# A change to a kernel

A Trainium2 kernel in Tile. Each change is traced through the code before it is run; then its result is given, and at the end why.

## The inputs

From the reference program:

~~~python
D_MODEL = 2048
BATCH = 1
SEQ = 512
DEPTH = 1
MIX_WIDTH = D_MODEL
GROUP_WIDTH = MIX_WIDTH // 2
ML_HEADS = 4
ML_HEAD_DIM = GROUP_WIDTH // ML_HEADS
RET_HEADS = 4
RET_HEAD_DIM = GROUP_WIDTH // RET_HEADS
SB_HEADS = 16
SB_HEAD_DIM = D_MODEL // SB_HEADS
CHUNK = 128
Q_BLOCK = 128
CONV_WIDTH = 4
FFN_HIDDEN = -(-8 * D_MODEL // (3 * 256)) * 256
IN0_WIDTH = 8 * GROUP_WIDTH + 2 * ML_HEADS
ROPE_BASE = 10000.0
EPS = 1e-6
kernel_name = "hybrid_mlstm_retention_stickbreaking_block"
_drawn_inputs = setup_inputs
def setup_inputs(seed: int = 0) -> dict:
    key = jax.random.key(seed)
    ks = jax.random.split(key, 24)
    f32 = jnp.float32
    dense = lambda k, fi, fo: jax.random.normal(k, (fi, fo), f32) * (fi ** -0.5)
    gain = lambda k, n: 1.0 + 0.02 * jax.random.normal(k, (n,), f32)
    b_gates0 = jnp.concatenate([
        0.1 * jax.random.normal(ks[3], (ML_HEADS,), f32),
        jnp.linspace(3.0, 6.0, ML_HEADS, dtype=f32) + 0.1 * jax.random.normal(ks[4], (ML_HEADS,), f32),
    ])
    return {
        "x": jax.random.normal(ks[0], (BATCH, SEQ, D_MODEL), f32),
        "norm_mix0": gain(ks[1], D_MODEL),
        "w_in0": dense(ks[2], D_MODEL, IN0_WIDTH),
        "b_gates0": b_gates0,
        "w_conv0": jax.random.normal(ks[5], (CONV_WIDTH, 2 * GROUP_WIDTH), f32) * (CONV_WIDTH ** -0.5),
        "g_ml0": gain(ks[6], GROUP_WIDTH),
        "g_ret0": gain(ks[7], GROUP_WIDTH),
        "w_out0": dense(ks[8], MIX_WIDTH, D_MODEL),
        "norm_ffn0": gain(ks[9], D_MODEL),
        "w_gu0": dense(ks[10], D_MODEL, 2 * FFN_HIDDEN),
        "w_down0": dense(ks[11], FFN_HIDDEN, D_MODEL),
        "norm_mix1": gain(ks[12], D_MODEL),
        "w_qkv1": dense(ks[13], D_MODEL, 3 * D_MODEL),
        "w_out1": dense(ks[14], D_MODEL, D_MODEL),
        "norm_ffn1": gain(ks[15], D_MODEL),
        "w_gu1": dense(ks[16], D_MODEL, 2 * FFN_HIDDEN),
        "w_down1": dense(ks[17], FFN_HIDDEN, D_MODEL),
        "final_norm": gain(ks[18], D_MODEL),
    }
def setup_inputs(seed=0):
    import zlib
    import numpy as np
    out = dict(_drawn_inputs(seed))
    spreads = {}
    factors = {'g_ml0': 7.412, 'g_ret0': 7.071, 'norm_ffn0': 4.227, 'final_norm': 2.843}
    for name, (base, spread) in spreads.items():
        noise = np.random.default_rng([zlib.crc32(name.encode()), seed]).standard_normal(out[name].shape)
        drawn = base * np.exp(spread * noise) if base else spread * noise
        out[name] = __import__('jax').numpy.asarray(drawn.astype(out[name].dtype))
    for name, factor in factors.items():
        out[name] = (out[name] * factor).astype(out[name].dtype)
    return out
~~~

## The kernel

This version passes the check below. Parts that the changes do not touch are left out, as marked.

~~~python
from contextlib import ExitStack
import numpy as np
import concourse.bacc as bacc
import concourse.bass as bass
import concourse.tile as tile
from concourse import mybir
from concourse._compat import with_exitstack
from concourse.bass_utils import run_bass_kernel_spmd
from concourse.masks import make_identity
F32 = mybir.dt.float32
F32R = mybir.dt.float32r
AF = mybir.ActivationFunctionType
ALU = mybir.AluOpType
P = 128
D = 2048
T = 512
KT = D // P
GW = 1024
NH = 4
HD = 256
CH = 128
NC = T // CH
CONV = 4
WOFF = (0, 512, 896, 1152, 1280)
FF = 5632
FT = FF // P
EPS = 1e-6
MASKED = 1.0e30
# ... lines 29 to 35 stand in the diff
    wp = ctx.enter_context(tc.tile_pool(name="wp", bufs=3))
    dram = ctx.enter_context(tc.tile_pool(name="dram", bufs=1, space=bass.MemoryType.DRAM))
    rp = ctx.enter_context(tc.tile_pool(name="rp", bufs=10, side="right"))
    accs = []
    ident = const.tile([P, P], F32, name="ident")
# ... lines 41 to 47 stand in the diff
    nc.scalar.copy(warm, mhalf)
    def r4(shape, dtype=F32):
        return rp.tile(shape, dtype, name="r4")
    pairs = []
    def res(m):
        return pairs[m % 8][:, m // 8, :]
    def weight(src):
        raw = wp.tile([P, WU], F32, name="raw")
        nc.sync.dma_start(out=raw, in_=src)
        return split(raw)
    def split(raw, hi=None, lo=None):
        if hi is None:
            hi, lo = wp.tile([P, WU], F32R, name="whi"), wp.tile([P, WU], F32R, name="wlo")
        nc.scalar.copy(hi, raw)
        nc.vector.tensor_tensor(out=lo, in0=raw, in1=hi.bitcast(F32), op=ALU.subtract)
        return hi, lo
    def mm3(acc, wh, wl, xh, xl, first, last):
        nc.tensor.matmul(acc, wh, xh, start=first, stop=False)
        nc.tensor.matmul(acc, wh, xl, start=False, stop=False)
        nc.tensor.matmul(acc, wl, xh, start=False, stop=last)
    def halves(pool, t, bufs):
        hi = pool.tile([P, T], F32R, name="hi", bufs=bufs)
        lo = pool.tile([P, T], F32R, name="lo", bufs=bufs)
        nc.scalar.copy(hi, t)
# ... lines 72 to 78 stand in the diff
            for i, sq in enumerate(squares):
                nc.tensor.matmul(col[:, c:c + 1], sq[:, c * P:(c + 1) * P], ones[:, 0:1], start=(c + i == 0),
                                 stop=(c == n - 1 and i == len(squares) - 1), skip_group_check=True)
        rs = const.tile([P, n], F32, name="rs")
        nc.vector.tensor_scalar(out=rs, in0=col, scalar1=1.0 / D, scalar2=EPS, op0=ALU.mult, op1=ALU.add)
        nc.gpsimd.tensor_tensor(out=rs, in0=rs, in1=mhalf[:, 0:n], op=ALU.pow)
        diag = work([P, n, P])
        for c in range(n):
            nc.vector.tensor_scalar_mul(diag[:, c, :], ident, rs[:, c:c + 1])
        row = psp.tile([P, n * P], F32, name="aux", bufs=aux_bufs)
        nc.tensor.matmul(row, ones, diag.rearrange("p c n -> p (c n)"), start=True, stop=True)
        if not copy:
            return row, rs
        rb = const.tile([P, n * P], F32, name="rb")
        nc.scalar.copy(rb, row)
# ... lines 94 to 101 stand in the diff
            for n in range(2):
                acc = acc_tile()
                for k in range(4):
                    mm3(acc, wh[:, n, k, :], wl[:, n, k, :], parts[k][0], parts[k][1], k == 0, k == 3)
                r = res(q + 8 * n)
# ... lines 107 to 115 stand in the diff
            nc.vector.tensor_tensor(out=out[:, :, 1, :], in0=src, in1=out[:, :, 0, :].bitcast(F32), op=ALU.subtract)
        def sums(q):
            a21, a11, a22, a12 = (ts[q][:, i, :] for i in range(4))
            s = r4([P, 4, HT])
            s1, s2, s3, s4 = (s[:, i, :] for i in range(4))
            nc.vector.tensor_sub(s1, a21, a22)
# ... lines 122 to 155 stand in the diff
                ks = slice(k * P, (k + 1) * P)
                last = k == KT // 2 - 1
                small = (acc[:, 0, :], wl[:, ks], cbs[k][:, c, 0, :])
                if last:
                    nc.tensor.matmul(*small, start=False, stop=False, skip_group_check=not first)
                nc.tensor.matmul(acc, wh[:, ks], cbs[k][:, c, :, :], start=(first and k == 0), stop=last,
                                 skip_group_check=not first)
                if not last:
                    nc.tensor.matmul(*small, start=False, stop=False, skip_group_check=not first)
        def block(i, s, raw):
            nc.sync.dma_start(out=raw, in_=src[i, s])
            return raw
        def added(x, y):
            t = r4([P, WU])
            nc.vector.tensor_add(t, x, y)
            return t
        b11 = block(0, 0, wp.tile([P, WU], F32, name="raw"))
        b21 = block(0, 1, r4([P, WU]) if j == 1 else wp.tile([P, WU], F32, name="raw"))
        b12 = block(1, 0, r4([P, WU]))
        b22 = block(1, 1, r4([P, WU]))
        a, b, c = (psp.tile([P, 2, HT], F32, name=n) for n in ("a", "b", "c"))
        one = ep.tile([P, 2, 2, HT], F32, name="e4")
        two = ep.tile([P, 2, 2, HT], F32, name="e4")
        wa, wb = split(b11), split(b21)
        last = KT // 2 - 1 if j == 0 else KT // 2
        product(a, wa, A11, True, range(last))
        product(b, wb, A12, True, range(last))
        product(a, wa, A11, True, range(last, KT // 2))
# ... lines 184 to 189 stand in the diff
        product(a, split(t2), S2, False)
        nc.scalar.copy(two[:, 1], a)
        t4 = added(t2, b21)
        product(c, split(q1), S1, True)
        nc.scalar.copy(two[:, 0], c)
        t3 = added(b12, b22)
        if between is not None:
            between()
        product(a, split(t3), S3, False)
        nc.vector.tensor_sub(two[:, 0], two[:, 0], a)
        product(c, split(b22), S4, False)
# ... lines 201 to 229 stand in the diff
            rv = raw.rearrange("p (k c) -> p k c", c=P)
            ks = slice(s * KT // 2, (s + 1) * KT // 2)
            for i in range(2):
                nc.gpsimd.tensor_copy(rv[:, :, 32 * i:32 * i + NH], gw[:, ks, i * NH:(i + 1) * NH])
            both = ep.tile([P, KT // 2, P], F32R, name="e4")
            nc.scalar.copy(both, rv)
# ... lines 236 to 274 stand in the diff
                nc.sync.dma_start(out=pd[n, :, e, :].rearrange("p (h t) -> p h t", h=2), in_=t)
            def done(one, two):
                x, y = one[:, :, 0, :], two[:, :, 0, :]
                if kind in (4, 5):
                    cos, sin = by_half(cst[:, 0, :]), by_half(cst[:, 1, :])
# ... lines 280 to 287 left out
                elif kind not in (2, 6):
                    for t in (x, y):
                        nc.vector.tensor_mul(t, t, norm[0])
                        if kind in (3, 7):
                            nc.scalar.activation(t, t, AF.Sigmoid if kind == 3 else AF.Silu)
# ... lines 293 to 375 stand in the diff
            vt = load(n)
            v = hp.tile([P, NC, HD + 1], F32, name="v", bufs=2)
            nc.gpsimd.memset(v[:, :, HD:HD + 1], 1.0)
            for e in range(2):
                tp = psh.tile([P, T], F32, name="tp", bufs=2)
                for i in range(NC):
                    nc.tensor.transpose(out=tp[:, i * CH:(i + 1) * CH], in_=vt[:, e, i * CH:(i + 1) * CH], identity=ident)
                for i in range(NC):
                    nc.scalar.activation(v[:, i, e * P:(e + 1) * P], tp[:, i * CH:(i + 1) * CH], AF.Copy,
# ... lines 385 to 391 stand in the diff
        def conv_silu(n, n0, name):
            x = load(n)
            z = hp.tile([P, 2, T], F32, name="z4", bufs=2)
            for e in range(2):
                wk = lambda j: wc[:, j, n0 + e:n0 + e + 1]
                nc.scalar.activation(z[:, e, :], x[:, e, :], AF.Copy, scale=wk(3))
                for j in (2, 1, 0):
                    sh = 3 - j
                    nc.vector.scalar_tensor_tensor(out=z[:, e, sh:], in0=x[:, e, 0:T - sh], scalar=wk(j),
# ... lines 401 to 408 stand in the diff
                for e in range(2):
# ... lines 410 to 417 stand in the diff
                take(j, num)
        def finish(h, hn, g0, gate, pool):
            parts = []
            for e in range(2):
                tp = psh.tile([P, T], F32, name="tp", bufs=2)
                for i in range(NC):
                    nc.tensor.transpose(out=tp[:, i * CH:(i + 1) * CH], in_=hn[:, i, e * P:(e + 1) * P], identity=ident)
                y = hp.tile([P, T], F32, name="y", tag="z", bufs=2)
                g = g0 + 2 * h + e
                nc.vector.scalar_tensor_tensor(out=y, in0=tp, scalar=gv[:, g:g + 1], in1=gate[:, e, :],
# ... lines 428 to 445 stand in the diff
                    if j < NC - 1:
                        nxt = hp.tile([P, 1], F32, name="bias", bufs=4)
# ... lines 448 to 471 stand in the diff
            ga = load(28 + h)
            dec = hp.tile([P, NC * CH], F32, name="dec", tag="dm", bufs=2)
# ... lines 474 to 515 stand in the diff
        norm = []
        def hidden(j):
            def done(gate, up):
# ... lines 519 to 574 stand in the diff
            total = ep.tile([P, 2, HT], F32, name="e4")
            def after(q):
                r = pairs[q][:, :, ts]
                sq = total if q == 0 else ep.tile([P, 2, HT], F32, name="e4")
                nc.scalar.activation(sq, r, AF.Square)
# ... lines 580 to 587 left out
                    acc = psd.tile([P, 2, HT], F32, name="mm", bufs=4)
# ... lines 589 to 599 left out
            row, _ = rms(lambda shape: ep.tile(shape, F32, name="e4"), psd, [total[:, n, :] for n in range(2)], 2, False)
# ... lines 601 to 615 left out
    mask = np.where(diff >= 0, 0.0, MASKED).astype(f)
    return dict(cs=cs, mask=mask, decay=dec.astype(f))
def _lay_out(i):
    c = np.ascontiguousarray
    def k_major(w):
        k, n = w.shape
        return w.reshape(k // P, P, n // P, P)
    def grouped(w):
# ... lines 624 to 631 stand in the diff
    return dict(
        xT=c(np.asarray(i["x"])[0].T),
        w_in=tiles.reshape(32, 2, 2, P, WU),
# ... lines 635 to 641 stand in the diff
    )
def kernel(**inputs):
    arrays = {**_lay_out(inputs), **_tables()}
    nc = bacc.Bacc("TRN2", target_bir_lowering=False, num_devices=1)
    args = {n: nc.dram_tensor(f"in_{n}", a.shape, mybir.dt.from_np(a.dtype), kind="ExternalInput").ap()
# ... lines 647 to 649 left out
        trunk(tc, outT=outT, **args)
    r = run_bass_kernel_spmd(nc, [{f"in_{n}": a for n, a in arrays.items()}], core_ids=[0])
    return np.ascontiguousarray(r.results[0]["outT"].T)[None]
~~~

## The check

Each version is built for the chip and then run in the instruction-level simulator with its race detector on. The run must end, and the outputs must be finite and agree with the reference within bounds. A version can fail by a data race, a semaphore race, a deadlock, NaN or inf, wrong values, a read of memory that it has not written, or a refusal by the build. The simulator fills memory that was never written with NaN and refuses most reads of bytes that still belong to an earlier tile. Tile gives a tile its slot at its first write; tiles of one tag take their slots in the order in which the code first writes them, while other ready work may be reordered; a deadlock over slots is found when the kernel is built.

## Change 1, to the kernel above

~~~diff
--- before.py
+++ after.py
@@ -29,7 +29,7 @@
 WU = 1024
 HT = T // 2
 @with_exitstack
-def trunk(ctx: ExitStack, tc: tile.TileContext, xT, w_in, w_gate, w_out, w_gu, w_down,
+def trunk(ctx: ExitStack, tc: tile.TileContext, xT, w_in, w_gate, w_out, w_gu, w_down, w_pairs,
           vec, b_gates, w_conv, cs, mask, decay, outT):
     nc = tc.nc
     const = ctx.enter_context(tc.tile_pool(name="const", bufs=1))
@@ -41,7 +41,8 @@
     make_identity(nc, ident)
     ones = const.tile([P, P], F32, name="ones")
     nc.vector.memset(ones, 1.0)
-    mhalf = const.tile([P, NC], F32, name="mhalf")
+    small = const.tile([P, 2 * NC], F32, name="small")
+    mhalf, bg = small[:, 0:NC], small[0:36, NC:NC + 1]
     nc.vector.memset(mhalf, -0.5)
     gv = const.tile([P, 64], F32, name="gv")
     warm = const.tile([P, NC], F32, name="warm")
@@ -72,7 +73,7 @@
         nc.vector.tensor_tensor(out=lo, in0=t, in1=hi.bitcast(F32), op=ALU.subtract)
         return hi, lo
     def acc_tile():
-        return accs[-1].tile([P, T], F32, name="mm", bufs=4)
+        return accs[-1].tile([P, T], F32, name="mm", bufs=3 if len(accs) == 1 else 4)
     def rms(work, psp, squares, n=NC, copy=True, aux_bufs=1):
         col = psp.tile([P, n], F32, name="aux", bufs=aux_bufs)
         for c in range(n):
@@ -94,8 +95,8 @@
         return rb, rs
     def repeated(row, n):
         return bass.AP(row.tensor, row.offset, [row.ap[0], [0, n], [1, T]])
-    def residual_gemm(src, parts, after=None):
-        for q in range(KT // 2):
+    def residual_gemm(src, parts, after=None, steps=range(KT // 2)):
+        for q in steps:
             wh, wl = weight(src[q])
             wh = wh.rearrange("p (n k c) -> p n k c", n=2, k=4)
             wl = wl.rearrange("p (n k c) -> p n k c", n=2, k=4)
@@ -107,9 +108,9 @@
                 nc.vector.tensor_add(r, r, acc)
             if after is not None:
                 after(q)
-    A11, A22, A12, S1, S2, S3, S4 = range(7)
-    def combinations(pool, g0, take, vector_scale=False):
-        total = const.tile([P, T], F32, name="total", tag="rb")
+    S1, S2, S3, S4, A11, A22, A12 = range(7)
+    def combinations(pool, g0, take, lag=1, first=A11):
+        total = None if g0 is None else const.tile([P, T], F32, name="total", tag="rb")
         cbs, ts = [], []
         def two(out, src):
             nc.scalar.copy(out[:, :, 0, :], src)
@@ -122,34 +123,36 @@
             nc.vector.tensor_sub(s2, s1, a11)
             nc.vector.tensor_sub(s3, a11, a21)
             nc.vector.tensor_add(s4, a12, s2)
-            two(cbs[q][:, 3:7], s)
+            two(cbs[q][:, 0:4], s)
         def combine(q, x):
-            t = r4([P, 4, HT])
-            for n in range(2):
+            t = x.rearrange("p n (h t) -> p (n h) t", h=2) if g0 is None else r4([P, 4, HT])
+            for n in range(0 if g0 is None else 2):
                 g = gv[:, g0 + q + 8 * n:g0 + q + 8 * n + 1]
                 half = t[:, 2 * n:2 * n + 2, :].rearrange("p h t -> p (h t)")
-                if vector_scale and n == 1:
+                if lag > 1 and n == 1:
                     nc.vector.tensor_scalar_mul(half, x[:, n, :], g)
                 else:
                     nc.scalar.activation(half, x[:, n, :], AF.Copy, scale=g)
             cb = pool.tile([P, 7, 2, HT], F32R, name="cb")
-            two(cb[:, 0:3], t[:, 1:4, :])
+            two(cb[:, first:7], t[:, first - 3:4, :])
             cbs.append(cb)
             ts.append(t)
-            take(q, t, two)
-            if q > 0:
-                sums(q - 1)
-            sq = r4([P, 2, T])
-            nc.scalar.activation(sq, x, AF.Square)
-            if q == 0:
-                nc.gpsimd.tensor_tensor(out=total, in0=sq[:, 0, :], in1=sq[:, 1, :], op=ALU.add)
-            else:
-                for n in range(2):
-                    nc.gpsimd.tensor_tensor(out=total, in0=total, in1=sq[:, n, :], op=ALU.add)
+            take(q)
+            if q >= lag:
+                sums(q - lag)
+            if g0 is not None:
+                sq = r4([P, 2, T])
+                nc.scalar.activation(sq, x, AF.Square)
+                if q == 0:
+                    nc.gpsimd.tensor_tensor(out=total, in0=sq[:, 0, :], in1=sq[:, 1, :], op=ALU.add)
+                else:
+                    for n in range(2):
+                        nc.gpsimd.tensor_tensor(out=total, in0=total, in1=sq[:, n, :], op=ALU.add)
             if q == KT // 2 - 1:
-                sums(q)
+                for late in range(q + 1 - lag, q + 1):
+                    sums(late)
         return total, cbs, combine
-    def strassen(j, src, cbs, ep, psp, done, between=None):
+    def strassen(j, src, cbs, ep, psp, done, between=None, ahead=None):
         def product(acc, w, c, first, ks=range(KT // 2)):
             wh, wl = w
             for k in ks:
@@ -184,6 +187,8 @@
         nc.scalar.copy(one[:, 1], a)
         product(b, wb, A12, True, range(last, KT // 2))
         yield
+        if ahead is not None:
+            ahead()
         nc.vector.tensor_add(one[:, 1], one[:, 1], b)
         q1 = added(b11, b12)
         t2 = added(q1, b22)
@@ -201,29 +206,36 @@
         nc.vector.tensor_sub(two[:, 1], c, two[:, 1])
         product(a, split(t4), A22, False)
         nc.scalar.copy(one[:, 0], a)
+        yield
         for x in (two, one):
             nc.vector.tensor_add(x[:, :, 0, :], x[:, :, 0, :], x[:, :, 1, :])
         done(one, two)
     def all_pairs(pairs_of_tiles, cbs, ep, psp, between):
-        steps = [strassen(j, src, cbs, ep, psp, done, between if j == 0 else None)
-                 for j, (src, done) in enumerate(pairs_of_tiles)]
+        steps = [strassen(j, src, cbs, ep, psp, done, between.get(j), *ahead)
+                 for j, (src, done, *ahead) in enumerate(pairs_of_tiles)]
         for step in steps[:2]:
             next(step)
-        for step in steps:
-            for _ in step:
-                pass
+        for j, step in enumerate(steps):
+            if j > 1:
+                next(step)
+            if j > 0:
+                next(steps[j - 1], None)
+            next(step)
+        next(step, None)
     def by_half(row):
         return bass.AP(row.tensor, row.offset, [row.ap[0], [HT, 2], [1, HT]])
     xq = xT.rearrange("(n q p) t -> q p n t", n=2, p=P)
     pd = dram.tile([32, P, 2, T], F32, name="pd")
-    gd = dram.tile([36, T], F32, name="gd")
+    rows = dram.tile([2, NH, T], F32, name="rows")
     with ExitStack() as proj:
         cbp = proj.enter_context(tc.tile_pool(name="cb0", bufs=KT // 2))
         ep = proj.enter_context(tc.tile_pool(name="ep0", bufs=4, side="right"))
         psp = proj.enter_context(tc.tile_pool(name="ps0", bufs=2, space=bass.MemoryType.PSUM))
-        gacc = [psp.tile([P, 2, HT], F32, name="aux") for _ in range(2)]
+        order = [24, 25, 26, 27, 16, 0, 4, 20, 8, 1, 5, 17, 2, 9, 6, 21, 3, 10, 18, 7, 28, 11, 22, 29, 30, 19, 31, 12, 23, 13, 14, 15]
+        gacc = psp.tile([P, T], F32, name="aux")
         gw = const.tile([P, KT, 2 * NH], F32, name="gw")
         bv = []
+        cols = []
         def gate_weight(s):
             raw = ep.tile([P, WU], F32, name="e4")
             nc.gpsimd.memset(raw, 0.0)
@@ -236,39 +248,98 @@
             nc.vector.tensor_tensor(out=both[:, :, 64:100], in0=rv[:, :, 0:36], in1=both[:, :, 0:36].bitcast(F32),
                                     op=ALU.subtract)
             bv.append(both)
-        def gate_products(q, t, two):
-            a21 = r4([P, 1, 2, HT], F32R)
-            two(a21, t[:, 0:1, :])
-            cb = cbs[q]
-            for s, xs in enumerate(((a21[:, 0], cb[:, A11]), (cb[:, A22], cb[:, A12]))):
-                for acc, x in zip(gacc, xs):
-                    nc.tensor.matmul(acc, bv[s][:, q, :], x, start=(q + s == 0), stop=(q == KT // 2 - 1 and s == 1))
-        total, cbs, combine = combinations(cbp, 0, gate_products, True)
+        plain = order[0:2]
+        pacc = [psp.tile([P, T], F32, name=n) for n in ("c", "c", "a", "b")]
+        wq = []
+        def products(q):
+            if q == 0:
+                for s in range(2):
+                    gate_weight(s)
+            wh, wl = (w.rearrange("p (n s c) -> p n s c", s=2, c=P) for w in wq[q])
+            for s in range(2):
+                xh, xl = (cbs[q][:, S4 + 2 * s:S4 + 2 * s + 2, i, :] for i in range(2))
+                first, last = q + s == 0, q == KT // 2 - 1 and s == 1
+                for n, acc in enumerate(pacc):
+                    mm3(acc, wh[:, n, s, :], wl[:, n, s, :], xh, xl, first, last)
+                for x in (xh, xl):
+                    nc.tensor.matmul(gacc, bv[s][:, q, :], x, start=first and x is xh, stop=last and x is xl)
+        total, cbs, combine = combinations(cbp, 0, products, 2, S4)
+        nc.sync.dma_start(out=gv, in_=vec)
         for q in range(KT // 2):
             x = r4([P, 2, T])
             nc.sync.dma_start(out=x, in_=xq[q])
+            raw = wp.tile([P, WU], F32, name="raw")
+            nc.sync.dma_start(out=raw.rearrange("p (n c) -> p n c", c=P),
+                              in_=w_in[plain[0]:plain[1] + 1, :, :, :, q * P:(q + 1) * P]
+                              .rearrange("n i s p c -> p (n i s) c"))
             if q == 0:
-                nc.sync.dma_start(out=gv, in_=vec)
                 nc.sync.dma_start(out=gw, in_=w_gate)
-                for s in range(2):
-                    gate_weight(s)
+            wq.append(split(raw))
             combine(q, x)
-        gsum = ep.tile([36, 2, 2, HT], F32, name="e4")
-        for acc, g in zip(gacc, (gsum[:, 0], gsum[:, 1])):
-            nc.scalar.copy(g, acc[64:100])
-            nc.vector.tensor_add(g, g, acc[0:36])
-        nc.vector.tensor_add(gsum[:, :, 0, :], gsum[:, :, 0, :], gsum[:, :, 1, :])
+        plain_out = [[ep.tile([P, 2, 2, HT], F32, name="e4") for _ in range(2)] for _ in plain]
+        for n, acc in enumerate(pacc):
+            nc.scalar.copy(plain_out[n // 2][n % 2][:, :, 0, :], acc.rearrange("p (h t) -> p h t", h=2))
+        gsum = r4([P, T])[0:36]
+        nc.scalar.copy(gsum, gacc[64:100])
+        nc.vector.tensor_add(gsum, gsum, gacc[0:36])
         cst = r4([P, 2, T])
         nc.sync.dma_start(out=cst, in_=cs)
+        nc.sync.dma_start(out=bg[0:NH, :], in_=b_gates[0:NH, :])
+        nc.sync.dma_start(out=bg[32:32 + NH, :], in_=b_gates[NH:2 * NH, :])
         norm = []
         def normalise():
             rb, rs = rms(r4, psp, [total], aux_bufs=2)
             norm.extend((by_half(rb), rs))
             for e in range(2):
                 nc.vector.tensor_mul(cst[:, e, :], cst[:, e, :], rb)
-            g = gsum[:, :, 0, :]
-            nc.vector.tensor_mul(g, g, by_half(rb[0:36, :]))
-            nc.sync.dma_start(out=gd.rearrange("p (h t) -> p h t", h=2), in_=g)
+            nc.vector.tensor_mul(gsum, gsum, rb[0:36, :])
+        def gates():
+            space = [r4([36, 2, T]) for _ in range(3)]
+            st = space[0][:, 0, :]
+            e, u, lg, d, f = (x[0:NH, n, :] for x, n in ((space[0], 1), (space[1], 0), (space[1], 1),
+                                                         (space[2], 0), (space[2], 1)))
+            fr, ig = gsum, gsum[0:NH, :]
+            nc.vector.tensor_scalar(out=ig, in0=ig, scalar1=bg[0:NH, :], scalar2=None, op0=ALU.add)
+            nc.vector.tensor_scalar(out=fr[32:32 + NH, :], in0=fr[32:32 + NH, :], scalar1=bg[32:32 + NH, :],
+                                    scalar2=None, op0=ALU.add)
+            nc.scalar.copy(f, fr[32:32 + NH, :])
+            nc.scalar.activation(e, f, AF.Abs)
+            nc.scalar.activation(e, e, AF.Exp, scale=-1.0)
+            nc.vector.tensor_scalar_add(u, e, 1.0)
+            nc.scalar.activation(lg, u, AF.Ln)
+            nc.vector.scalar_tensor_tensor(out=d, in0=u, scalar=-1.0, in1=e, op0=ALU.add, op1=ALU.subtract)
+            nc.vector.reciprocal(u, u)
+            nc.vector.tensor_mul(d, d, u)
+            nc.vector.tensor_sub(lg, lg, d)
+            lf = e
+            nc.vector.scalar_tensor_tensor(out=lf, in0=f, scalar=0.0, in1=lg, op0=ALU.min, op1=ALU.subtract)
+            b, c, m = f, u, lg
+            carry = const.tile([NH, NC + 1], F32, name="carry", tag="warm")
+            nc.vector.memset(carry, 0.0)
+            nc.gpsimd.memset(st, 0.0)
+            for i in range(NC):
+                s = slice(i * CH, (i + 1) * CH)
+                last = slice((i + 1) * CH - 1, (i + 1) * CH)
+                nc.vector.tensor_tensor_scan(out=b[:, s], data0=ones[0:NH, :], data1=lf[:, s], initial=0.0,
+                                             op0=ALU.mult, op1=ALU.add)
+                nc.vector.tensor_sub(c[:, s], ig[:, s], b[:, s])
+                nc.vector.tensor_tensor_scan(out=m[:, s], data0=c[:, s], data1=c[:, s],
+                                             initial=carry[:, i:i + 1], op0=ALU.max, op1=ALU.max)
+                nc.vector.tensor_add(carry[:, i + 1:i + 2], b[:, last], m[:, last])
+            nc.vector.tensor_copy(st[0:NH, :], c)
+            bm = d
+            nc.vector.tensor_add(bm, b, m)
+            nc.scalar.activation(st[32:32 + NH, :], bm, AF.Exp, scale=-1.0)
+            nc.sync.dma_start(out=rows[0], in_=m)
+            nc.sync.dma_start(out=rows[1], in_=b)
+            tp = psp.tile([P, T], F32, name="aux")
+            for i in range(NC):
+                nc.tensor.transpose(out=tp[:, i * P:i * P + 36], in_=st[:, i * CH:(i + 1) * CH],
+                                    identity=ident[0:36, 0:36])
+            cols.append(const.tile([P, NC, 2, NH], F32, name="cols", tag="gw"))
+            tv = tp.rearrange("p (i c) -> p i c", i=NC)
+            for n in range(2):
+                nc.vector.tensor_copy(cols[0][:, :, n, :], tv[:, :, 32 * n:32 * n + NH])
         def stored(n):
             kind = n // 4
             def store(e, t):
@@ -293,83 +364,25 @@
                 store(0, x)
                 store(1, y)
             return done
-        order = [24, 25, 16, 20, 26, 17, 21, 27, 18, 22, 8, 19, 23, 9, 10, 11, 0, 4, 1, 5, 2, 6, 3, 7,
-                 28, 29, 30, 31, 12, 13, 14, 15]
-        all_pairs([(w_in[n], stored(n)) for n in order], cbs, ep, psp, normalise)
-    rs = norm[1]
+        for n, out in zip(plain, plain_out):
+            stored(n)(*out)
+        all_pairs([(w_in[n], stored(n)) for n in order[2:]], cbs, ep, psp, {0: normalise})
+        gates()
+    rs, cols = norm[1], cols[0]
     held = ExitStack()
     yp = held.enter_context(tc.tile_pool(name="yp", bufs=4, side="right", reuse_waits="tile"))
     psh = held.enter_context(tc.tile_pool(name="psh", bufs=1, space=bass.MemoryType.PSUM, reuse_waits="tile"))
     accs.append(psh)
     with ExitStack() as mix:
         hp = mix.enter_context(tc.tile_pool(name="hp", bufs=1, reuse_waits="tile"))
-        bg = hp.tile([36, 1], F32, name="bg", bufs=1)
-        mask_sb = hp.tile([P, CH], F32, name="mask_sb", bufs=1)
-        wc = hp.tile([P, CONV, KT], F32, name="wc", bufs=1)
-        def load_constants():
-            nc.sync.dma_start(out=mask_sb, in_=mask)
-            nc.sync.dma_start(out=wc, in_=w_conv)
-            nc.sync.dma_start(out=bg[0:NH, :], in_=b_gates[0:NH, :])
-            nc.sync.dma_start(out=bg[32:32 + NH, :], in_=b_gates[NH:2 * NH, :])
-        rows = dram.tile([2, NH, T], F32, name="rows")
-        cols = hp.tile([P, NC, 36], F32, name="cols", bufs=1)
-        def gates():
-            row = lambda name: hp.tile([NH, T], F32, name=name, tag="gr", bufs=7)
-            fr = hp.tile([36, T], F32, name="fr", tag="gr", bufs=7)
-            nc.sync.dma_start(out=fr, in_=gd)
-            ig = row("g0")
-            nc.vector.tensor_scalar(out=ig, in0=fr[0:NH, :], scalar1=bg[0:NH, :], scalar2=None, op0=ALU.add)
-            nc.vector.tensor_scalar(out=fr[32:32 + NH, :], in0=fr[32:32 + NH, :], scalar1=bg[32:32 + NH, :],
-                                    scalar2=None, op0=ALU.add)
-            f = row("g2")
-            nc.scalar.copy(f, fr[32:32 + NH, :])
-            e = row("g3")
-            nc.scalar.activation(e, f, AF.Abs)
-            nc.scalar.activation(e, e, AF.Exp, scale=-1.0)
-            u = row("g4")
-            nc.vector.tensor_scalar_add(u, e, 1.0)
-            lg = row("g5")
-            nc.scalar.activation(lg, u, AF.Ln)
-            d = hp.tile([NH, T], F32, name="d", tag="gr", bufs=7)
-            nc.vector.scalar_tensor_tensor(out=d, in0=u, scalar=-1.0, in1=e, op0=ALU.add, op1=ALU.subtract)
-            nc.vector.reciprocal(u, u)
-            nc.vector.tensor_mul(d, d, u)
-            nc.vector.tensor_sub(lg, lg, d)
-            lf = row("g3")
-            nc.vector.scalar_tensor_tensor(out=lf, in0=f, scalar=0.0, in1=lg, op0=ALU.min, op1=ALU.subtract)
-            b = row("g2")
-            c = row("g4")
-            m = row("g5")
-            one = row("g1")
-            nc.vector.memset(one, 1.0)
-            carry = hp.tile([NH, NC + 1], F32, name="carry", bufs=1)
-            nc.vector.memset(carry, 0.0)
-            st = hp.tile([36, T], F32, name="st", tag="bc", bufs=2)
-            nc.gpsimd.memset(st, 0.0)
-            for i in range(NC):
-                s = slice(i * CH, (i + 1) * CH)
-                last = slice((i + 1) * CH - 1, (i + 1) * CH)
-                nc.vector.tensor_tensor_scan(out=b[:, s], data0=one[:, s], data1=lf[:, s], initial=0.0,
-                                             op0=ALU.mult, op1=ALU.add)
-                nc.vector.tensor_sub(c[:, s], ig[:, s], b[:, s])
-                nc.vector.tensor_tensor_scan(out=m[:, s], data0=c[:, s], data1=c[:, s],
-                                             initial=carry[:, i:i + 1], op0=ALU.max, op1=ALU.max)
-                nc.vector.tensor_add(carry[:, i + 1:i + 2], b[:, last], m[:, last])
-            nc.vector.tensor_copy(st[0:NH, :], c)
-            bm = row("g3")
-            nc.vector.tensor_add(bm, b, m)
-            nc.scalar.activation(st[32:32 + NH, :], bm, AF.Exp, scale=-1.0)
-            nc.gpsimd.dma_start(out=rows[0], in_=m)
-            nc.gpsimd.dma_start(out=rows[1], in_=b)
-            return st
-        def gate_columns(st):
-            tp = psh.tile([P, T], F32, name="aux", bufs=1)
-            for i in range(NC):
-                nc.tensor.transpose(out=tp[:, i * P:i * P + 36], in_=st[:, i * CH:(i + 1) * CH],
-                                    identity=ident[0:36, 0:36])
-            nc.vector.tensor_copy(cols, tp.rearrange("p (i c) -> p i c", i=NC)[:, :, 0:36])
-        def load(n, name="ld", bufs=4):
-            t = hp.tile([P, 2, T], F32, name=name, bufs=bufs)
+        ahead = {}
+        for n in (20, 16, 24):
+            ahead[n] = r4([P, 2, T])
+            nc.sync.dma_start(out=ahead[n], in_=pd[n])
+        def load(n):
+            if n in ahead:
+                return ahead[n]
+            t = hp.tile([P, 2, T], F32, name="ld", bufs=4)
             nc.sync.dma_start(out=t, in_=pd[n])
             return t
         def values(n):
@@ -385,7 +398,7 @@
                                          scale=rs[:, i:i + 1])
             return v
         def two_parts(t, name):
-            hi, lo = (hp.tile([P, 2, T], F32R, name=name + x, bufs=1) for x in "hl")
+            hi, lo = (hp.tile([P, 2, T], F32R, name=name + x, bufs=2) for x in "hl")
             nc.scalar.copy(hi, t)
             nc.vector.tensor_tensor(out=lo, in0=t, in1=hi.bitcast(F32), op=ALU.subtract)
             return hi, lo
@@ -401,8 +414,8 @@
                                                    in1=z[:, e, sh:], op0=ALU.mult, op1=ALU.add)
             nc.scalar.activation(z, z, AF.Silu)
             return two_parts(z, name)
-        def core(qT, kT, v, weigh, take, width):
-            w = hp.tile([P, WOFF[NC]], F32, name="w", bufs=1)
+        def scores(qT, kT, weigh):
+            w = hp.tile([P, WOFF[NC]], F32, name="w", bufs=2)
             for i in range(NC):
                 ks, l0 = slice(i * CH, (i + 1) * CH), min(i, NC - 2) * CH
                 sc = psh.tile([P, T], F32, name="tp", bufs=2)
@@ -410,8 +423,10 @@
                     mm3(sc[:, l0:T], kT[0][:, e, ks], kT[1][:, e, ks], qT[0][:, e, l0:T], qT[1][:, e, l0:T],
                         e == 0, e == 1)
                 weigh(i, w[:, WOFF[i]:WOFF[i + 1]], sc[:, i * CH:T])
+            return w
+        def sums(w, v, take, width):
             for j in range(NC):
-                num = psh.tile([P, T], F32, name="num", bufs=1)
+                num = psh.tile([P, T], F32, name="num", bufs=2)
                 for i in range(j + 1):
                     o = WOFF[i] + (j - i) * CH
                     nc.tensor.matmul(num[:, 0:width], w[:, o:o + CH], v[:, i, 0:width], start=(i == 0), stop=(i == j))
@@ -428,18 +443,18 @@
                                                op0=ALU.mult, op1=ALU.mult)
                 parts.append(halves(pool, y, 4))
             return parts
-        def mlstm_head(h, pool):
+        def mlstm_head(h, pool, out):
             kT = conv_silu(4 + h, 8 + 2 * h, "kT")
             qT = conv_silu(h, 2 * h, "qT")
             v = values(8 + h)
             ga = load(12 + h)
-            bc = hp.tile([P, 2, T], F32, name="bc", bufs=2)
+            bc = hp.tile([P, 2, T], F32, name="bc", bufs=1)
             nc.sync.dma_start(out=bc, in_=rows[:, h, :].partition_broadcast(P))
             dm = hp.tile([P, NC, CH], F32, name="dm", bufs=2)
             mb = bass.AP(mask_sb.tensor, mask_sb.offset, [mask_sb.ap[0], [0, NC], mask_sb.ap[1]])
             nc.vector.tensor_tensor(out=dm, in0=bc[:, 0, :].rearrange("p (i l) -> p i l", i=NC), in1=mb, op=ALU.add)
             def weigh(i, w, sc):
-                bias = cols[:, i, h:h + 1]
+                bias = cols[:, i, 0, h:h + 1]
                 for j in range(i, NC):
                     src = dm[:, i, :] if j == i else bc[:, 0, j * CH:(j + 1) * CH]
                     nc.scalar.activation(w[:, (j - i) * CH:(j - i + 1) * CH], src, AF.Exp, scale=-1.0, bias=bias)
@@ -448,24 +463,27 @@
                         nc.vector.tensor_add(nxt, bias, bc[:, 1, (j + 1) * CH - 1:(j + 1) * CH])
                         bias = nxt
                 nc.vector.scalar_tensor_tensor(out=w, in0=sc, scalar=HD ** -0.5, in1=w, op0=ALU.mult, op1=ALU.mult)
+            w = scores(qT, kT, weigh)
+            yield
             hn = hp.tile([P, NC, HD], F32, name="hn", bufs=2)
             rd = hp.tile([P, NC], F32, name="rd", bufs=2)
             ss = hp.tile([P, NC], F32, name="ss", bufs=2)
             def take(i, num):
                 r = rd[:, i:i + 1]
                 nc.scalar.activation(r, num[:, HD:HD + 1], AF.Abs)
-                nc.vector.tensor_max(r, r, cols[:, i, 32 + h:33 + h])
+                nc.vector.tensor_max(r, r, cols[:, i, 1, h:h + 1])
                 nc.vector.reciprocal(r, r)
                 nc.vector.tensor_scalar_mul(hn[:, i, :], num[:, 0:HD], r)
                 junk = hp.tile([P, HD], F32, name="junk", tag="z", bufs=2)
                 nc.scalar.activation(junk, hn[:, i, :], AF.Square, accum_out=ss[:, i:i + 1])
-            core(qT, kT, v, weigh, take, HD + 1)
+            sums(w, v, take, HD + 1)
             nc.vector.tensor_scalar(out=ss, in0=ss, scalar1=1.0 / HD, scalar2=EPS, op0=ALU.mult, op1=ALU.add)
             nc.gpsimd.tensor_tensor(out=ss, in0=ss, in1=mhalf, op=ALU.pow)
             for i in range(NC):
                 nc.vector.tensor_scalar_mul(hn[:, i, :], hn[:, i, :], ss[:, i:i + 1])
-            return finish(h, hn, 48, ga, pool)
-        def retention_head(h, pool):
+            yield
+            out.extend(finish(h, hn, 48, ga, pool))
+        def retention_head(h, pool, out):
             kT = two_parts(load(20 + h), "kT")
             qT = two_parts(load(16 + h), "qT")
             v = values(24 + h)
@@ -474,42 +492,61 @@
             nc.sync.dma_start(out=dec, in_=decay[h])
             def weigh(i, w, sc):
                 nc.vector.tensor_mul(w, sc, dec[:, 0:(NC - i) * CH])
+            w = scores(qT, kT, weigh)
+            yield
             hn = hp.tile([P, NC, HD], F32, name="hn", bufs=2)
             mv = hp.tile([P, NC, 2], F32, name="mv", bufs=2)
-            rr = hp.tile([P, NC], F32, name="rr", bufs=2)
+            rr, shift = (hp.tile([P, NC], F32, name=n, bufs=2) for n in ("rr", "shift"))
             def take(i, num):
                 bs = hp.tile([P, 6], F32, name="bs", bufs=2)
                 nc.vector.bn_stats(out=bs, in_=num[:, 0:HD])
-                nc.vector.tensor_copy(hn[:, i, :], num[:, 0:HD])
+                nc.scalar.copy(hn[:, i, :], num[:, 0:HD])
                 nc.vector.bn_aggr(out=mv[:, i, :], in_=bs)
-            core(qT, kT, v, weigh, take, HD)
+            sums(w, v, take, HD)
             nc.vector.tensor_scalar_add(rr, mv[:, :, 1], EPS)
             nc.gpsimd.tensor_tensor(out=rr, in0=rr, in1=mhalf, op=ALU.pow)
+            nc.vector.scalar_tensor_tensor(out=shift, in0=mv[:, :, 0], scalar=-1.0, in1=rr, op0=ALU.mult, op1=ALU.mult)
             for i in range(NC):
-                nc.vector.tensor_scalar(out=hn[:, i, :], in0=hn[:, i, :], scalar1=mv[:, i, 0:1], scalar2=rr[:, i:i + 1],
-                                        op0=ALU.subtract, op1=ALU.mult)
-            return finish(h, hn, 56, ga, pool)
-        first = [retention_head(h, hp) for h in (0, 1)]
-        load_constants()
-        for q in range(KT // 2):
-            pairs.append(r4([P, 2, T]))
-            nc.sync.dma_start(out=pairs[q], in_=xq[q])
-        st = gates()
-        second = [retention_head(h, yp) for h in (2, 3)]
-        residual_gemm(w_out[2], first[0] + first[1])
-        gate_columns(st)
-        third = [mlstm_head(h, hp) for h in (0, 1)]
-        residual_gemm(w_out[3], second[0] + second[1])
-        fourth = [mlstm_head(h, yp) for h in (2, 3)]
-        residual_gemm(w_out[0], third[0] + third[1])
+                nc.scalar.activation(hn[:, i, :], hn[:, i, :], AF.Identity, scale=rr[:, i:i + 1],
+                                     bias=shift[:, i:i + 1])
+            yield
+            out.extend(finish(h, hn, 56, ga, pool))
+        mask_sb = hp.tile([P, CH], F32, name="mask_sb", bufs=1)
+        wc = hp.tile([P, CONV, KT], F32, name="wc", bufs=1)
+        parts = [[] for _ in range(4)]
+        heads = [retention_head(h, (hp, yp)[h // 2], parts[h // 2]) for h in range(NH)]
+        heads += [mlstm_head(h, (hp, yp)[h // 2], parts[2 + h // 2]) for h in range(NH)]
+        def go(h):
+            if h < len(heads):
+                next(heads[h], None)
+        def load_residual():
+            nc.sync.dma_start(out=mask_sb, in_=mask)
+            nc.sync.dma_start(out=wc, in_=w_conv)
+            for q in range(KT // 2):
+                pairs.append(r4([P, 2, T]))
+                nc.sync.dma_start(out=pairs[q], in_=xq[q])
+        fill = iter([(n, q) for n in range(3) for q in range(KT // 2)])
+        FILL = (0, 0, 2, 3, 3, 5, 3, 4, 4)
+        go(0)
+        for h in range(len(heads) + 1):
+            go(h + 1)
+            if h > 0:
+                go(h - 1)
+            go(h)
+            if h == 1:
+                load_residual()
+            for _ in range(FILL[h]):
+                n, q = next(fill)
+                residual_gemm(w_out[(2, 3, 0)[n]], parts[n], steps=[q])
+        fourth = parts[3]
     resd = dram.tile([KT // 2, P, 2, T], F32, name="resd")
     hd = dram.tile([FT, P, T], F32, name="hd")
     with ExitStack() as gu:
         cbp = gu.enter_context(tc.tile_pool(name="cb1", bufs=KT // 2, reuse_waits="tile"))
-        def spill(q, t, two):
+        def spill(q):
             nc.sync.dma_start(out=resd[q], in_=pairs[q])
         total, cbs, combine = combinations(cbp, 16, spill)
-        residual_gemm(w_out[1], fourth[0] + fourth[1], after=lambda q: combine(q, pairs[q]))
+        residual_gemm(w_out[1], fourth, after=lambda q: combine(q, pairs[q]))
         held.close()
         ep = gu.enter_context(tc.tile_pool(name="ep1", bufs=4, side="right", reuse_waits="tile"))
         psf = gu.enter_context(tc.tile_pool(name="psf", bufs=2, space=bass.MemoryType.PSUM, reuse_waits="tile"))
@@ -519,56 +556,72 @@
                 gate, up = gate[:, :, 0, :], up[:, :, 0, :]
                 nc.vector.tensor_mul(gate, gate, by_half(norm[0]))
                 nc.scalar.activation(gate, gate, AF.Silu)
+                nc.vector.tensor_mul(up, up, by_half(norm[0]))
                 nc.vector.tensor_mul(up, up, gate)
                 nc.sync.dma_start(out=hd[j].rearrange("p (h t) -> p h t", h=2), in_=up)
             return done
         all_pairs([(w_gu[j], hidden(j)) for j in range(FT)], cbs, ep, psf,
-                  lambda: norm.extend(rms(r4, psf, [total])))
-        parts = []
-        for i in range(0, 4, 2):
-            raw, hi, lo = r4([P, 2, T]), r4([P, 2, T], F32R), r4([P, 2, T], F32R)
-            nc.sync.dma_start(out=raw, in_=hd[i:i + 2].rearrange("j p t -> p j t"))
-            nc.vector.tensor_mul(raw, raw, repeated(norm[0], 2))
-            nc.scalar.copy(hi, raw)
-            nc.vector.tensor_tensor(out=lo, in0=raw, in1=hi.bitcast(F32), op=ALU.subtract)
-            parts += [(hi[:, e, :], lo[:, e, :]) for e in range(2)]
+                  {0: lambda: norm.extend(rms(r4, psf, [total]))})
+        yd = [dram.tile([KT // 2, P, 2, T], F32, name="yd%d" % i) for i in range(4)]
+        def plainly(g, out):
+            parts = []
+            for i in range(4 * g, 4 * g + 4, 2):
+                raw, hi, lo = r4([P, 2, T]), r4([P, 2, T], F32R), r4([P, 2, T], F32R)
+                nc.sync.dma_start(out=raw, in_=hd[i:i + 2].rearrange("j p t -> p j t"))
+                nc.scalar.copy(hi, raw)
+                nc.vector.tensor_tensor(out=lo, in0=raw, in1=hi.bitcast(F32), op=ALU.subtract)
+                parts += [(hi[:, e, :], lo[:, e, :]) for e in range(2)]
+            _, cbs, combine = combinations(cbp, None, lambda q: None)
+            for q in range(KT // 2):
+                x = ep.tile([P, 2, T], F32, name="e4")
+                nc.sync.dma_start(out=x, in_=hd[4 * g + 4 + q:4 * g + 13 + q:8].rearrange("j p t -> p j t"))
+                wh, wl = (w.rearrange("p (n k c) -> p n k c", n=2, k=4) for w in weight(w_down[g][q]))
+                y = r4([P, 2, T])
+                for n in range(2):
+                    acc = psf.tile([P, T], F32, name="abc"[(2 * q + n) % 3])
+                    for k in range(4):
+                        mm3(acc, wh[:, n, k, :], wl[:, n, k, :], parts[k][0], parts[k][1], k == 0, k == 3)
+                    nc.scalar.copy(y[:, n, :], acc)
+                nc.sync.dma_start(out=out[q], in_=y)
+                combine(q, x)
+            return cbs
+        def added_up(q, a, b, out):
+            r = []
+            def ahead():
+                for src in (a, b):
+                    r.append(r4([P, 2, T]))
+                    nc.sync.dma_start(out=r[-1], in_=src[q])
+            def done(one, two):
+                for x in r:
+                    for n, t in enumerate((one[:, :, 0, :], two[:, :, 0, :])):
+                        nc.vector.tensor_add(t, t, x[:, n, :].rearrange("p (h t) -> p h t", h=2))
+                for n, t in enumerate((one[:, :, 0, :], two[:, :, 0, :])):
+                    nc.sync.dma_start(out=out[q][:, n, :].rearrange("p (h t) -> p h t", h=2), in_=t)
+            return done, ahead
+        for i, (a, b) in enumerate(((resd, yd[0]), (yd[1], yd[2]))):
+            cbs = plainly(5 * i, yd[2 * i])
+            all_pairs([(w_pairs[i, q], *added_up(q, a, b, yd[2 * i + 1])) for q in range(KT // 2)], cbs, ep, psf, {})
     with ExitStack() as down:
         dp = down.enter_context(tc.tile_pool(name="dp", bufs=2, reuse_waits="tile"))
         ep = down.enter_context(tc.tile_pool(name="ep2", bufs=4, side="right", reuse_waits="tile"))
         psd = down.enter_context(tc.tile_pool(name="psd", bufs=1, space=bass.MemoryType.PSUM, reuse_waits="tile"))
-        accs.append(psd)
+        raw = dp.tile([P, 4, T], F32, name="hr", bufs=1)
+        parts = dp.tile([P, 4, 2, 2, HT], F32R, name="hs", bufs=1)
+        nc.sync.dma_start(out=raw, in_=hd[FT - 4:FT].rearrange("j p t -> p j t"))
+        src, hi, lo = raw.rearrange("p j (x t) -> p j x t", x=2), parts[:, :, :, 0, :], parts[:, :, :, 1, :]
+        nc.scalar.copy(hi, src)
+        nc.vector.tensor_tensor(out=lo, in0=src, in1=hi.bitcast(F32), op=ALU.subtract)
+        kept = []
         for q in range(KT // 2):
-            pairs[q] = dp.tile([P, 2, T], F32, name="res", bufs=8)
-            nc.sync.dma_start(out=pairs[q], in_=resd[q])
-        def group(g):
-            raw = dp.tile([P, 4, T], F32, name="hr")
-            both = dp.tile([P, 4, 2, T], F32R, name="hs")
-            nc.sync.dma_start(out=raw, in_=hd[4 * g:4 * g + 4].rearrange("j p t -> p j t"))
-            nc.vector.tensor_mul(raw, raw, repeated(norm[0], 4))
-            if g < FT // 4 - 1:
-                src, hi, lo = raw, both[:, :, 0, :], both[:, :, 1, :]
-            else:
-                both = both.rearrange("p j x (h t) -> p j x h t", h=2)
-                src, hi, lo = raw.rearrange("p j (x t) -> p j x t", x=2), both[:, :, :, 0, :], both[:, :, :, 1, :]
-            nc.scalar.copy(hi, src)
-            nc.vector.tensor_tensor(out=lo, in0=src, in1=hi.bitcast(F32), op=ALU.subtract)
-            return [(hi[:, e], lo[:, e]) for e in range(4)] if g < FT // 4 - 1 else both
-        kept = []
-        def keep(q):
             raw = wp.tile([P, WU], F32, name="raw")
             nc.sync.dma_start(out=raw, in_=w_down[FT // 4 - 1][q])
+            pairs[q] = dp.tile([P, 2, T], F32, name="res", bufs=8)
+            nc.sync.dma_start(out=pairs[q], in_=yd[3][q])
             if q < 5:
                 hi, lo = r4([P, WU], F32R), r4([P, WU], F32R)
             else:
                 hi, lo = (dp.tile([P, WU], F32R, name="kept", bufs=6) for _ in range(2))
             kept.append(split(raw, hi, lo))
-        for g in range(FT // 4 - 1):
-            nxt = group(g + 1)
-            if g == FT // 4 - 2:
-                for q in range(KT // 2):
-                    keep(q)
-            residual_gemm(w_down[g], parts)
-            parts = nxt
         ov = outT.rearrange("(n q p) t -> q p n t", n=2, p=P)
         for hf in range(2):
             ts = slice(hf * HT, (hf + 1) * HT)
@@ -624,8 +677,12 @@
         k, n = w.shape
         v = w.reshape(k // 512, 4, P, 2, n // 256, P)
         return c(v.transpose(0, 4, 2, 3, 1, 5)).reshape(k // 512, n // 256, P, WU)
+    def paired(w):
+        v = w.reshape(2, 8, P, 2, 8, P)
+        return c(v.transpose(4, 3, 0, 2, 1, 5)).reshape(8, 2, 2, P, WU)
     w_in = np.asarray(i["w_in0"])
     w_gu = np.asarray(i["w_gu0"])
+    w_down = np.asarray(i["w_down0"])
     tiles = c(k_major(w_in[:, :8 * GW]).reshape(2, 8, P, 64, P).transpose(3, 0, 2, 1, 4)).reshape(64, 2, P, WU)
     gu = k_major(w_gu).reshape(2, 8, P, 2, FT, P)
     vec = np.concatenate([np.asarray(i[n]).reshape(-1, P) for n in ("norm_mix0", "norm_ffn0", "final_norm", "g_ml0", "g_ret0")])
@@ -635,7 +692,8 @@
         w_gate=c(w_in[:, 8 * GW:].reshape(KT, P, 2 * NH).transpose(1, 0, 2)),
         w_out=grouped(np.asarray(i["w_out0"])),
         w_gu=c(gu.transpose(4, 3, 0, 2, 1, 5)).reshape(FT, 2, 2, P, WU),
-        w_down=grouped(np.asarray(i["w_down0"])),
+        w_down=grouped(w_down),
+        w_pairs=np.stack([paired(w_down[k * P:(k + 16) * P]) for k in (4, 24)]),
         vec=c(vec.T),
         b_gates=c(np.asarray(i["b_gates0"]).reshape(2 * NH, 1)),
         w_conv=c(np.asarray(i["w_conv0"]).reshape(CONV, KT, P).transpose(2, 0, 1)),
~~~

### Trace

**1. Hunks in order.**
- `w_pairs` argument; `small` holds `mhalf` and `bg`; `mm` has 3 banks while only `psh` is in `accs`; `residual_gemm` gains `steps`.
- `cb` indices are renumbered; `combinations` gains `lag`, `first` and a `g0=None` form.
- `strassen` gains a second yield and `ahead`; `all_pairs` interleaves three parts.
- Column tiles 24 and 25 are multiplied plainly during the load, in banks `c,c,a,b`; `gacc` is one bank.
- `gates` moves into proj, on `r4` slots, with `carry` in tag `warm` and `cols` in tag `gw`.
- Mix heads become three-part generators; `kT/qT` parts, `w` and `num` get 2 buffers, `bc` 1.
- `hd` is normalised at its source; down becomes plain groups, two Strassen groups and a final group through `yd`.

**2. Renumbering.** `S1..S4` are 0..3, A11=4, A22=5, A12=6. `t` is (a21,a11,a22,a12). With `first=A11`, `cb[:,4:7]` takes `t[:,1:4]`: correct. With `first=S4`, `cb[:,3:7]` takes all four, so slot 3 temporarily holds a21. Does `two(cbs[q][:, 0:4], s)` destroy it too early? `take(q)` is traced before `sums(q - lag)`, so Tile orders the overwrite after the matmul reads. With lag 2, q=2 does sums(0), q=7 does sums(5), then `range(6, 8)` does 6 and 7. Lag 1 ends with 7. None is missed.

**3. Plain product.** `w_in[24:26]` as `(n i s)` gives 8 blocks of 128, filling 1024 columns. `wh[:, n, s, :]` selects column tile n and K half s. s=0 reads cb 3,4 (K half 0, both time halves); s=1 reads 5,6. `plain_out[n // 2][n % 2]` matches `one`/`two`. The output is [P,512] and the moving view [P,2,256]: equal counts, at most one bank. The Trainium skill does not say whether a builder compares ranks. Each bank has one group, started at q+s=0 and stopped at q=7,s=1.

**4. Gates product.** High columns 0:36 and low columns 64:100 both multiply xh and xl into `gacc`; `gsum` adds the two ranges, and each vector add has one PSUM operand. `gw` is loaded and `gate_weight` run before the first matmul at q=0.

**5. PSUM.** Proj has a,b,c at 2 plus aux at 2: 8 banks. Mix has tp 2, mm 3, num 2: 7. psf has 6 plus aux 1. `held.close()` precedes psf. `bn_stats` and `scalar.copy` read one `num` bank; Tile orders those engines.

**6. `all_pairs`.** Parts run 0.1, 1.1, 0.2, 0.3, 1.2, 2.1, 1.3, 2.2, and so on; the last 3 comes from `next(step, None)`. e4 has 4 slots: one0, one1, two0 are written, 0.3 frees two, then two1 and one2 fit. `plain_out` takes 4 after the raws and `bv` are finished, and its own stores release them. Could lines left out take more e4 slots? They are not printed, so this rests there.

**7. r4, 10 slots, proj.** `gsum` and `cst` 2, step 0 b12,b22 2, step 1 b21,b12,b22 3: 7. q1, t2, t4 make 10. t3 needs one back: q1 ends after `split(q1)` and t2 after t4 and its split, all traced earlier. Then `diag` uses slots freed by these. In the down pairs, `ahead` adds 2 in place of gsum and cst: the same 10, with the same release. `plainly` keeps 4 plus y and s. No cycle.

**8. Moved gate rows.** f, e, u, lg, d lie in three tiles. `lf = e` is computed from f before `b` overwrites f; `bm = d` comes after d's last use; `ones[0:NH, :]` is 128 wide, as each chunk is. `bg` rows 0:4 and 32:36 are loaded and only those rows read. `st` is zeroed over 36 rows, and the transposes fill the columns read by `tv`. `carry` is 20 bytes in a tag sized to its largest tile. `rows` is written before the partition broadcast reads it.

**9. Norm.** Tiles 24–27 are kind 6 and stored unscaled, as `elif kind not in (2, 6)` requires. `normalise` runs in 0.2; the first scaled done follows. `gv` is now loaded before the loop.

**10. Mix schedule.** Head 1 finishes at h=2, before the first fill of parts[0]. Fill totals are 0,0,2,5,8,13,16,20,24. parts[1] is complete at h=4, before fills 8..12. Head 4 writes hp halves at h=5, after 8 fills released parts[0]; head 6 writes yp at h=7, after 16 fills released parts[1]. parts[2] is complete at h=6, before fill 16. `ld`: ga of two heads leaves two slots for k, q, v in sequence. v, w and hn each have at most two heads live. `pairs` needs 8 r4 slots; the three `ahead` tiles were read by head 0's first part.

**11. Mix space, bytes.** const 512+512+32+256+32+32+2048+512=3936; wp 36864; rp 40960; yp 16384. hp: ld 16384, v 8256, z4 8192, kT/qT 32768, bc 4096, dm 4096, w 10240, hn 8192, z 4096, hi/lo 16384, mask and wc 768, small tiles 512, sum 113984. The total is 212128, against about 208 KiB. Proj is 3936+36864+40960+114688+16384=212832, with growth only in `small` (16 to 32 bytes) and `carry`. Both fit, narrowly, with 32-byte rounding.

**12. Retention scale.** `Identity` with scale rr and bias −mean·rr equals (x−mean)·rr. `shift` is written after the power on rr.

**13. Down.** Plain tiles 0–3 and 20–23, pairs 4–19 and 24–39, final 40–43: all 44. `4 * g + 4 + q:4 * g + 13 + q:8` yields two tiles, 11 and 19 at q=7,g=0. `paired` gives q, n, s, p, k, c, matching `src[i, s]`. yd1 = resd+yd0+pairs, and yd3 = yd1+yd2+pairs. `hd` has the norm on both gate and up, and every later norm multiply is removed. `parts` keeps its [j, time half, hi/lo] layout. `kept` takes all 10 r4 slots after their earlier users end; the printed code after it uses ep.

**14. Weighing.** No certain fault was found. The riskiest access is slot 3 of `cb`, used as a21 and then S4, which closes at `take(q)` preceding `sums(q - lag)`. The narrow space and the unprinted rope lines leave some doubt. The forecast is that it should pass.

Verdict before the run: it passes the check (chance of passing: 77 in 100).

### Result

The version passed the check.

## Why change 1 passed

A near version deadlocked:

~~~text
DeadlockException: Deadlock detected!
Tile r4_16663 (needed by I-16664, InstTensorTensor from kernel.py::173) is waiting for a slot of tag 'r4' (without tag= or offset=, a tile's tag is its name) of pool 'rp' (bufs=10); all of that tag's slots are held by r4_16544, r4_16546, r4_16552, r4_16554, r4_16602, r4_16604, r4_16608, r4_16610, r4_16612, r4_16661.
Tile raw_16902 (needed by I-16903, InstDMACopy from kernel.py::169) is waiting for a slot of tag 'raw' (without tag= or offset=, a tile's tag is its name) of pool 'wp' (bufs=3); all of that tag's slots are held by raw_16550, raw_16606, raw_16900.
[cut]
~~~

From that version to this one:

~~~diff
--- before.py
+++ after.py
@@ -173,6 +173,4 @@
             nc.vector.tensor_add(t, x, y)
             return t
-        if ahead is not None:
-            ahead()
         b11 = block(0, 0, wp.tile([P, WU], F32, name="raw"))
         b21 = block(0, 1, r4([P, WU]) if j == 1 else wp.tile([P, WU], F32, name="raw"))
@@ -190,4 +188,6 @@
         product(b, wb, A12, True, range(last, KT // 2))
         yield
+        if ahead is not None:
+            ahead()
         nc.vector.tensor_add(one[:, 1], one[:, 1], b)
         q1 = added(b11, b12)
@@ -574,8 +574,8 @@
             _, cbs, combine = combinations(cbp, None, lambda q: None)
             for q in range(KT // 2):
-                x = r4([P, 2, T])
+                x = ep.tile([P, 2, T], F32, name="e4")
                 nc.sync.dma_start(out=x, in_=hd[4 * g + 4 + q:4 * g + 13 + q:8].rearrange("j p t -> p j t"))
                 wh, wl = (w.rearrange("p (n k c) -> p n k c", n=2, k=4) for w in weight(w_down[g][q]))
-                y = ep.tile([P, 2, T], F32, name="e4")
+                y = r4([P, 2, T])
                 for n in range(2):
                     acc = psf.tile([P, T], F32, name="abc"[(2 * q + n) % 3])
~~~

One of the tightest places is the ten `r4` slots in the pair steps after `plainly`. `all_pairs` runs the first parts of steps 0 and 1 before step 0's second part. Here `ahead()` stands after that first `yield`, so only step 0 has its two `r4([P, 2, T])` loads then: 2, plus step 0's `b12`, `b22` and step 1's `b21`, `b12`, `b22`, make 7. `q1`, `t2` and `t4` make 10. `t3` then reuses a slot: `q1`'s last readers are `t2` and `split(q1)`, both traced before it.

In the near version `ahead()` stood before the first `yield`, so both steps loaded early: 4 + 5 = 9. `q1` took the tenth slot and `t2` found none. The message fits: ten holders, and the waiter is the add in `added`. By number order they are likely the two `ahead` pairs, the five blocks and `q1` (r4_16661), with r4_16663 as `t2`. `q1` cannot end before `t2` reads it. The `raw` wait then follows: a held block is still needed by the stalled sums.

The rule, from the message and Tile's tag slots, is that a tag's tile waits until one of its `bufs` slots is released. The differing lines also exchange the tags of `x` and `y`; the message does not blame that exchange.

On a chip. No chip run of this version is shown, and a pass in the simulator leaves that open.

The trace in hindsight. The forecast was right. Step 7 decided it: "`ahead` adds 2 in place of gsum and cst: the same 10, with the same release" recounts as 2 + 2 + 3 + 3. It did not remark that placing `ahead()` before the `yield` would add two more. 

Step 6 rested on left-out lines for further `e4` use, and step 3 left a rank comparison open; the pass settles both for the build and simulator. Step 11's sums, 212128 and 212832 against about 208 KiB, recount, and the build found room. Step 6 did not count `x` on `e4` inside `plainly`; with a lag of 1, about two are live of four.

To carry over. When prefetch loads are added to interleaved generators sharing one tag, count the slots held by every generator already started at the tightest point, and check on which side of the first `yield` the loads are written.
